# A change to a kernel

A Trainium2 kernel in Tile. Each change is traced through the code before it is run; then its result is given, and at the end why.

## The inputs

From the reference program:

~~~python
D_MODEL = 1024
BATCH = 1
SEQ = 2048
DEPTH = 1
N_META = 16
D_SSM = D_MODEL // 2
D_POOL = D_MODEL - D_SSM
SSM_GROUP = 16
SSM_GROUPS = D_SSM // SSM_GROUP
SSM_STATE = 64
POOL_WINDOWS = (2, 4, 8, 16)
POOL_GROUPS = len(POOL_WINDOWS)
POOL_GROUP_DIM = D_POOL // POOL_GROUPS
D_FF = ((8 * D_MODEL // 3 + 255) // 256) * 256
STEP_MIN = 1e-3
STEP_MAX = 1e-1
EPS = 1e-6
_first_inputs = first_inputs
_narrow_inputs = first_inputs
CHUNK = 64
D_MIX = D_MODEL
D_ATT = D_MIX // 2
N_ATT_HEADS = 8
ATT_HEAD_DIM = D_ATT // N_ATT_HEADS
LEFT_CHUNKS = 8
BAND = (LEFT_CHUNKS + 1) * CHUNK
REL_CLIP = 128
D_GLA_V = D_MIX - D_ATT
N_GLA_HEADS = 4
D_GLA_K = D_GLA_V // 2
GLA_HEAD_K = D_GLA_K // N_GLA_HEADS
GLA_HEAD_V = D_GLA_V // N_GLA_HEADS
GLA_LOW_RANK = 16
GLA_TAU = 16.0
D_PLE = 256
LN_EPS = 1e-5
RMS_EPS = 1e-6
DEEPNORM_ALPHA = (2.0 * DEPTH) ** 0.25
DEEPNORM_BETA = (8.0 * DEPTH) ** -0.25
D_IN_PROJ = 4 * D_ATT + 2 * D_GLA_K + 2 * D_GLA_V + GLA_LOW_RANK
def setup_inputs(seed=0):
    out = dict(first_inputs(seed))
    for name, value in second_inputs(seed + 1).items():
        if name != "x":
            out[name + "_2"] = value
    return out
def setup_inputs(seed=0):
    import zlib
    import numpy as np
    out = dict(_drawn_inputs(seed))
    spreads = {}
    factors = {}
    for name, (base, spread) in spreads.items():
        noise = np.random.default_rng([zlib.crc32(name.encode()), seed]).standard_normal(out[name].shape)
        drawn = base * np.exp(spread * noise) if base else spread * noise
        out[name] = __import__('jax').numpy.asarray(drawn.astype(out[name].dtype))
    for name, factor in factors.items():
        out[name] = (out[name] * factor).astype(out[name].dtype)
    return out
~~~

## The kernel

This version passes the check below. Parts that the changes do not touch are left out, as marked.

~~~python
from contextlib import ExitStack
import concourse.bass as bass
import concourse.tile as tile
from concourse import mybir
F32 = mybir.dt.float32
F32R = mybir.dt.float32r
I32 = mybir.dt.int32
AF = mybir.ActivationFunctionType
ALU = mybir.AluOpType
PSUM = bass.MemoryType.PSUM
D = 1024
KT = 8
S = 2048
NMETA = 16
L = S + NMETA
BLOCKS = ((0, 400), (400, 384), (784, 384), (1168, 384), (1552, 256), (1808, 256))
NBLK = len(BLOCKS)
NB = 400
T = 8
NCH = L // T
NCR = S // T
# ... lines 22 to 24 left out
NFF = 22
EPS = 1e-6
LN_EPS = 1e-5
# ... lines 28 to 30 left out
class Build:
# ... lines 32 to 35 left out
    def tt(self, o, x, y, op, eng=None):
        return (eng or self.dve).tensor_tensor(out=o, in0=x, in1=y, op=op)
    def ts(self, o, x, s1, op0, s2=None, op1=None, eng=None):
        kw = {} if op1 is None else {"op1": op1}
        (eng or self.dve).tensor_scalar(out=o, in0=x, scalar1=s1, scalar2=s2, op0=op0, **kw)
    def stt(self, o, x, s, y, op0, op1):
        return self.dve.scalar_tensor_tensor(out=o, in0=x, scalar=s, in1=y, op0=op0, op1=op1)
    def fn(self, o, x, func, **kw):
        return self.act.activation(out=o, in_=x, func=func, **kw)
    def load(self, o, i):
        self.nc.sync.dma_start(out=o, in_=i)
    def store(self, o, i):
        self.nc.scalar.dma_start(out=o, in_=i)
    def rstd(self, p, ps, n, scale, eps, name, bufs=1, keep=None):
        v = (keep or p).tile([128, n], F32, tag=name, name=name, bufs=bufs)
        self.ts(v, ps, scale, ALU.mult, eps, ALU.add)
        return self.rsqrt(p, v, n)
    def rsqrt(self, p, v, n):
        y = p.tile([128, n], F32, tag="rs_y", name="rs_y")
        self.fn(y, v, AF.Abs_reciprocal_sqrt)
        t = p.tile([128, n], F32, tag="rs_t", name="rs_t")
        self.tt(t, y, y, ALU.mult)
        self.stt(t, t, -0.5, v, ALU.mult, ALU.mult)
        self.stt(v, t, 1.5, y, ALU.add, ALU.mult)
        return v
    def load_raw(self, wp, src, shape, keep=None, eng=None):
        if keep is not None and keep is self.fin:
            raw = keep.tile(shape, F32, tag=f"wr{shape[1]}", name="wr", bufs=1)
        else:
            raw = wp.tile(shape, F32, tag="wr", name="wr", bufs=2)
        self.load(raw, src)
        return raw, wp, shape, keep, eng
    def split_w(self, raw, wp, shape, keep=None, eng=None):
        if shape[1] == 2 and not keep:
            t = self.w2.tile([128, 2, 2, 128], F32R, tag="w2", name="w2")
            hi, lo = t[:, 0], t[:, 1]
            self.fn(hi, raw, AF.Copy)
            self.tt(lo, raw, hi.bitcast(F32), ALU.subtract, eng=eng or self.pool)
# ... lines 74 to 80 stand in the diff
                    ctx.enter_context(self.tc.issue_after(i.ins))
            return self.split_in(raw, keep or wp, shape, bufs, n, eng)
    def split_in(self, raw, p, shape, bufs, n, eng):
        hi = p.tile(shape, F32R, tag="wh" + n, name="wh", bufs=bufs)
        self.fn(hi, raw, AF.Copy)
        lo = p.tile(shape, F32R, tag="wl" + n, name="wl", bufs=bufs)
        self.tt(lo, raw, hi.bitcast(F32), ALU.subtract, eng=eng or self.pool)
# ... lines 88 to 103 stand in the diff
                    for m in range(n - 16 and 16, n):
                        yield a[src][m], sh, None, None
                else:
                    for i in range(4):
                        yield a[src][i // 2, i % 2], [128, 4, n], None, None
        def gate(m, keep=None):
            yield a["w_ple_gate_2"][m], sh, keep, self.dve if m % 2 else None
            yield a["w_ple_2"][m], [128, 2, 128], keep, self.dve
        for b in range(4):
            for m in range(8):
                yield a["w_out_2"][m], sh, None, self.dve if m % 2 else None
                if b == 3 and m >= 3:
                    yield from gate(m, self.fin)
            for m in range(8 if b < 3 else 3):
                yield from gate(m)
    def get_w(self, ahead=1):
        def more():
            d = next(self.w_all, None)
            if d is not None:
                self.w_raw.append(self.load_raw(self.wp, *d))
            return bool(self.w_raw)
        while len(self.w_next) < 1 + ahead and (self.w_raw or more()):
            self.w_next.append(self.split_w(*self.w_raw.pop(0)))
        if not self.w_raw:
            more()
        return self.w_next.pop(0)
    def mm3(self, ps, hi, lo, xh, xl, first=True, last=True):
        n = len(hi)
        for k in range(n):
            self.pe.matmul(ps, lhsT=hi[k], rhs=xh[k], start=(first and k == 0), stop=False)
            self.pe.matmul(ps, lhsT=hi[k], rhs=xl[k], start=False, stop=False)
            self.pe.matmul(ps, lhsT=lo[k], rhs=xh[k], start=False, stop=(last and k == n - 1))
    def tree(self, p, sq, n, eng, tag):
        t4 = p.tile([128, 4, n], F32, tag=tag + "4", name="t4")
        eng.tensor_tensor(out=t4, in0=sq[:, 0:4], in1=sq[:, 4:8], op=ALU.add)
        eng.tensor_tensor(out=t4[:, 0:2], in0=t4[:, 0:2], in1=t4[:, 2:4], op=ALU.add)
        t1 = p.tile([128, n], F32, tag=tag + "1", name="t1")
        eng.tensor_tensor(out=t1, in0=t4[:, 0], in1=t4[:, 1], op=ALU.add)
        return t1
    def run(self):
        tc, a = self.tc, self.a
# ... lines 145 to 151 stand in the diff
                                    ("gg_d", [512, S], F32), ("gv_d", [S, 528], F32), ("mix_d", [D, S], F32)):
                setattr(self, name, dram.tile(shape, dt, name=name))
            const = self.const = ctx.enter_context(tc.tile_pool(name="const", bufs=1))
            self.vec = {}
# ... lines 156 to 164 left out
    def phase_mix(self):
# ... lines 166 to 177 left out
        with ExitStack() as ctx:
            sp = self.sp = ctx.enter_context(tc.tile_pool(name="ssm", bufs=1))
            psx = self.psx = ctx.enter_context(tc.tile_pool(name="psx", bufs=2, space=PSUM))
            xp = ctx.enter_context(tc.tile_pool(name="xa", bufs=1, side="right"))
# ... lines 182 to 234 left out
        t0, n = BLOCKS[b]
# ... lines 236 to 246 left out
        sc = xp.tile([128, 4, 128], F32, tag="vp", name="pw_sc", bufs=3)
# ... lines 248 to 273 left out
        t0, n = BLOCKS[b]
# ... lines 275 to 290 left out
        t0 = BLOCKS[b][0]
# ... lines 292 to 298 left out
        tiles = self.tiles_of(b)
        t0, n = BLOCKS[b]
# ... lines 301 to 304 left out
        ps = psa.tile([128, NB], F32, tag="acc", name="r1_ps")
# ... lines 306 to 312 left out
        hi, lo = w
        t0, n = BLOCKS[b]
        ps = psa.tile([128, NB], F32, tag="acc", name="acc")[:, 0:n]
        ks = range(KT)
# ... lines 317 to 326 left out
        ps = psa.tile([128, 512], F32, tag="acc", name="acc")
# ... lines 328 to 337 left out
        ps = psa.tile([128, 4, 128], F32, tag="acc", name="band_ps")
# ... lines 339 to 343 left out
        pt = xp.tile([128, 4, 128], F32, tag="vp", name="vp", bufs=3)
        self.fn(pt, ps, AF.Copy)
        yield
        ps2 = psa.tile([128, 4, 128], F32, tag="acc", name="pw_ps")
# ... lines 348 to 351 left out
        t0 = (i - 1) * 128
# ... lines 353 to 355 left out
        tt, ts, stt = self.tt, self.ts, self.stt
        def pt(name, shape=None):
            return sp.tile(shape or [128, G], F32, name=name)
        def tmp(name, shape=None, bufs=1):
            return self.st_.tile(shape or [128, G], F32, tag="tmp_" + name, name="tmp_" + name, bufs=bufs)
        pc = {}
# ... lines 362 to 381 left out
        lr, li, step, mag, ang = pt("lr"), pc["lam_im"], pt("step"), pt("mag"), pt("ang")
# ... lines 383 to 398 left out
        r2 = tmp("r2")
# ... lines 400 to 408 left out
            def tl(i):
                t = self.st_.tile([128, full], F32, tag=f"cm{tg}{i}", name=f"cm{i}")[:, 0:n]
                return t if len(shape) == 2 else t.rearrange("p (g w) -> p g w", w=shape[2])
# ... lines 412 to 444 left out
        nr, t1, t2, den = tmp("nr"), tmp("n1"), tmp("n2"), tmp("den")
# ... lines 446 to 471 left out
        for _ in range(3):
# ... lines 473 to 527 left out
    def sl(self, name, shape, bufs=2):
        return self.sp.tile(shape, F32, tag=name, name=name, bufs=bufs)
    def ssm_build(self, bt):
        psx, a, tl = self.psx, self.a, self.sl
        tt, pool, dve = self.tt, self.pool, self.dve
# ... lines 533 to 549 left out
        ps = psx.tile([128, GB, 128], F32, tag="y", name="m1t_ps")
# ... lines 551 to 554 left out
        ps = psx.tile([16, GB, 128], F32, tag="y", name="k_ps")
# ... lines 556 to 586 left out
    def ssm_run(self, bt):
        psx, tt, pool = self.psx, self.tt, self.pool
        def tl(name, shape, bufs=2):
            return self.sr.tile(shape, F32, tag=name, name=name, bufs=bufs)
# ... lines 591 to 596 left out
        for g in range(GB):
# ... lines 598 to 621 left out
            th = tl("th", [128, NCR])
# ... lines 623 to 627 left out
    def split(self, o_hi, o_lo, x, eng=None):
        self.fn(o_hi, x, AF.Copy)
        self.tt(o_lo, x, o_hi.bitcast(F32), ALU.subtract, eng=eng or self.pool)
    def add_sq(self, s, x, first, eng=None):
        if first:
            self.fn(s, x, AF.Square)
            return
        t = self.tmp("sq", 2)
# ... lines 636 to 641 stand in the diff
        lo = self.tp.tile([128, 512], F32R, tag="rr" if self.fp is not None and self.tot_n % 2 else "rs_t", name="sl")
        self.fn(hi, s, AF.Copy)
        self.tt(lo, s, hi.bitcast(F32), ALU.subtract)
        self.pe.matmul(ps, lhsT=self.ones_r, rhs=hi, start=True, stop=False)
        self.pe.matmul(ps, lhsT=self.ones_r, rhs=lo, start=False, stop=True)
        return ps
# ... lines 648 to 653 stand in the diff
            self.tp = ctx.enter_context(tc.tile_pool(name="tmp", bufs=1, side="right"))
            self.wp = ctx.enter_context(tc.tile_pool(name="wring", bufs=2, side="right"))
            self.xr = [x0, ctx.enter_context(tc.tile_pool(name="xring1", bufs=20, side="right"))]
            self.x_n = 0
            self.g2s = self.tp.tile([128, 4], F32, name="g2s")
            self.ts(self.g2s, self.vec["ssm_norm_g"], 0.5, ALU.mult)
# ... lines 660 to 679 stand in the diff
            self.ps_v = ctx.enter_context(tc.tile_pool(name="psv", bufs=2, space=PSUM))
            with tc.tile_pool(name="att", bufs=1) as self.ap_, tc.tile_pool(name="gla", bufs=1) as self.gp, \
                    tc.tile_pool(name="pss", bufs=1, space=PSUM) as self.ps_s, \
                    tc.tile_pool(name="pst", bufs=2, space=PSUM) as self.ps_t:
# ... lines 684 to 691 left out
                xs = self.proj_in(1)
# ... lines 693 to 696 left out
                self.stage, self.rate = 3, 2.4
                self.drain(0)
                self.drain(1)
                self.out_block(1, self.out_block(0, self.out_in(0, 0), 1))
                self.drain(2)
                xin = self.out_block(2, self.out_in(2, 0), 3)
# ... lines 703 to 708 stand in the diff
    def xtile(self, at=None):
# ... lines 710 to 890 stand in the diff
    def pump(self, n=1.0):
        self.credit = min(self.credit + n * self.rate, 3.0)
        while self.credit >= 1 and self.fill and self.fill[0][0] <= self.stage:
            self.credit -= 1
# ... lines 895 to 918 left out
        hi, lo = w
# ... lines 920 to 924 left out
    def load_x(self, src, cols, n=KT, k0=0, at=None):
        xs = []
        for k in range(k0, n):
            raw = self.tmp("raw", 4)
            self.load(raw, src[k * 128:(k + 1) * 128, cols])
            x = self.xtile(at)
            self.fn(x[0], raw, AF.Copy)
            self.tt(x[1], raw, x[0].bitcast(F32), ALU.subtract)
            xs.append(x)
        return xs
    def proj_in(self, half):
        return [self.load_x(self.h2_d, slice(half * 1024 + i * 512, half * 1024 + i * 512 + 512)) for i in range(2)]
    def evac(self):
# ... lines 938 to 944 stand in the diff
        t0 = half * 1024
        def tokens(src, n, done):
            for cb in range(2):
                ws = [self.get_w(), self.get_w(0)]
                for t in range(8):
# ... lines 950 to 952 left out
                    for k in range(KT):
                        whi, wlo = ws[k // 4]
                        xh, xl = x[k][0][:, c], x[k][1][:, c]
                        self.pe.matmul(pt, lhsT=xh, rhs=whi[:, k % 4], start=(k == 0), stop=False)
                        self.pe.matmul(pt, lhsT=xh, rhs=wlo[:, k % 4], start=False, stop=False)
# ... lines 958 to 963 stand in the diff
            for e in range(2):
                self.fn(o[:, :, e, e], pv[:, :, e], AF.Copy)
            for e in range(2):
                self.tt(o[:, :, e, 1 - e], pv[:, :, e], o[:, :, e, e].bitcast(F32), ALU.subtract)
            self.store(self.vh_d[t:t + 128, cb * 512:(cb + 1) * 512], o.rearrange("p j e x d -> p (j e x d)").bitcast(F32))
# ... lines 969 to 977 left out
        for dst, tiles, scale in ((("q", 4, -0.125), ("k", 4, 1.0)),
# ... lines 979 to 981 left out
            for m in range(tiles):
                w = self.get_w()
                for i in range(2):
                    pt = self.ps_p.tile([128, 512], F32, tag="p", name="pt")
                    self.mmp(pt, w, xs[i])
                    r, c = slice(m * 128, m * 128 + 128), slice(t0 + i * 512, t0 + i * 512 + 512)
                    if dst in "qk":
                        hi, lo = (self.evac().bitcast(F32R) for _ in range(2))
                        self.fn(hi, pt, AF.Copy, scale=scale)
# ... lines 991 to 996 stand in the diff
                        self.fn(o, pt, AF.Copy, scale=scale)
# ... lines 998 to 1008 stand in the diff
            self.store(self.eb_d[:, h * 768:(h + 1) * 768], e[:, 0:768])
    def att_setup(self):
        p = self.ap_
        self.PT = [[p.tile([128, 4, 128], F32R, name=f"pt{n}{i}") for i in range(3)] for n in "hl"]
        for pt in self.PT:
# ... lines 1014 to 1022 left out
                bias = p.tile([128, 640], F32, tag="bias", name="bias", bufs=2)
# ... lines 1024 to 1078 left out
        rs = p.tile([128, 1], F32, tag="rsm", name="rsm", bufs=4)
# ... lines 1080 to 1083 left out
    CHUNKS = (((0, 1), (1, 1), (0, 0), None), ((0, 2), (1, 2), (0, 3), (1, 3)), (None, (1, 5), (0, 4), (1, 4)))
    def att_turn(self, cur, ch):
        blocks = cur[6]
        xs = [x for x in range(4) if self.CHUNKS[ch][x] in blocks]
# ... lines 1088 to 1090 left out
        tp = self.ps_t.tile([128, 4, 128], F32, tag="t", name="tp")
# ... lines 1092 to 1094 left out
        hi, lo = self.PT[0][ch], self.PT[1][ch]
# ... lines 1096 to 1100 left out
        pv = self.ps_v.tile([128, 256], F32, tag="v", name="pv")
# ... lines 1102 to 1109 left out
        hi, lo = slice(e * 64, e * 64 + 64), slice(64 - e * 64, 128 - e * 64)
        tmp = self.tmp("sq", 2)[:, 0:256]
# ... lines 1112 to 1152 left out
        nxt = self.gla_gates(*units[0])
# ... lines 1154 to 1169 left out
    def gl_tile(self, name, shape=None, bufs=1):
        return self.gp.tile(shape or [128, 256], F32, tag=name, name=name, bufs=bufs)
    def gla_gates(self, nb, hp):
        tl, tt = self.gl_tile, self.tt
# ... lines 1174 to 1191 left out
        self.fn(az, z, AF.Abs, bias=b)
        self.ts(mn, z, b, ALU.add, 0.0, ALU.min)
        self.fn(az, az, AF.Exp, scale=-1.0)
        self.fn(az, az, AF.Ln, bias=self.ones[:, 0:1])
# ... lines 1196 to 1199 left out
        self.fn(eL, Lc, AF.Exp, scale=1.0 / 16)
        self.fn(en, Lc, AF.Exp, scale=-1.0 / 16)
# ... lines 1202 to 1204 left out
        self.fn(ed, ed, AF.Exp, scale=1.0 / 16)
# ... lines 1206 to 1209 left out
        tl, tt = self.gl_tile, self.tt
# ... lines 1211 to 1218 left out
        tt(kp, k, eL, ALU.mult, eng=self.pool)
        tt(ed, k, ed, ALU.mult, eng=self.pool)
# ... lines 1221 to 1224 left out
        tp = self.ps_t.tile([128, 2, 64], F32, tag="t", name="ktps")
# ... lines 1226 to 1229 left out
        at, kt = self.attm[pr % 2], self.ktp[pr % 2]
# ... lines 1231 to 1241 left out
        at, kt = x
# ... lines 1243 to 1267 left out
        sq = self.tmp("sq", 2)
        self.fn(sq, O.rearrange("p a b -> p (a b)"), AF.Square)
        ps = self.total(sq, self.ps_v, "v", 2)
        rr = self.rstd(self.tp, ps, 512, 1.0 / 128, EPS, "rr")
        gg, gt = self.tmp("raw", 4), self.tmp("raw", 4)
# ... lines 1273 to 1275 left out
        self.fn(gt, gg, AF.Tanh, scale=0.5)
# ... lines 1277 to 1288 left out
    def out_block(self, b, xin, nxt=None):
        a, vec = self.a, self.vec
        c = slice(b * 512, b * 512 + 512)
        x2, pp = self.out_in(b, 1)
        xs = xin + x2
        rr, xin, kept = [], None, []
# ... lines 1295 to 1316 left out
        for m in range(KT):
# ... lines 1318 to 1322 left out
            if m == 5 and nxt is not None:
                self.drain(nxt)
                xin = self.out_in(nxt, 0)
        n = self.out_norm(b, res)
        self.todo = [[n], [n], [n]]
# ... lines 1328 to 1337 left out
        pt = self.ps_p.tile([128, n], F32, tag="p", name="pg")
        self.mmp(pt, w, [(x[0][:, cs], x[1][:, cs]) for x in rr])
        th = self.tmp("t", 2)[:, 0:n]
# ... lines 1341 to 1344 left out
        self.last = ia, self.stt(r, th, 0.5, r, ALU.mult, ALU.add)
    def last_gates(self, c, rr, pp, ws):
        N = 256
        norms = []
        tiles = [self.x1("res", 0).bitcast(F32) for _ in range(KT)]
        for m in range(3):
            self.out_gate(m, self.get_w(), self.get_w(), rr, pp, tiles[m], slice(0, 512))
        for part in range(2):
            cs = slice(part * N, part * N + N)
            res = [t[:, cs] for t in tiles]
            sz = self.fin.tile([128, N], F32, tag="sz", name="sz", bufs=1)
# ... lines 1356 to 1369 left out
        for _ in range(2):
            next(norms[1], None)
    def last_norm(self, cols, h, pm, N, last):
        vec, p = self.vec, self.fin
        mz = p.tile([128, N], F32, tag="mz", name="mz", bufs=1)
        self.ts(mz, pm, 1.0 / D, ALU.mult)
        pv = self.ps_n.tile([128, N], F32, tag="v", name="pv", bufs=2)
        for k in range(KT):
            self.tt(h[k], h[k], mz, ALU.subtract, eng=self.pool if k % 3 == 2 else self.dve)
            sq = p.tile([128, N], F32, tag="sq", name="sq", bufs=3)
# ... lines 1380 to 1384 left out
                    sq0, sv = sq, p.tile([128, N], F32, tag="sv", name="sv", bufs=1)
# ... lines 1386 to 1397 left out
        vec = self.vec
        sz = self.tmp("s", 2)
# ... lines 1400 to 1402 left out
        ps = self.total(sz, self.ps_v, "v", 2)
        mz, sv = self.tmp("s", 2), self.tmp("s", 2)
# ... lines 1405 to 1409 left out
        ps = self.total(sv, self.ps_v, "v", 2)
# ... lines 1411 to 1416 left out
def layouts(i):
# ... lines 1418 to 1425 left out
    def w(m):
        K,N=m.shape
# ... lines 1428 to 1473 left out
~~~

## The check

Each version is built for the chip and then run in the instruction-level simulator with its race detector on. The run must end, and the outputs must be finite and agree with the reference within bounds. A version can fail by a data race, a semaphore race, a deadlock, NaN or inf, wrong values, a read of memory that it has not written, or a refusal by the build. The simulator fills memory that was never written with NaN and refuses most reads of bytes that still belong to an earlier tile. Tile gives a tile its slot at its first write; tiles of one tag take their slots in the order in which the code first writes them, while other ready work may be reordered; a deadlock over slots is found when the kernel is built. The race detector takes semaphore waits and drains, with what follows from them, as order. Queue order serves between TensorE's matmuls and transposes, except in the row-tile case below; on another engine it does not order a compute instruction's write after an earlier compute instruction's read, whatever the distance. It also counts as data races, when nothing orders them, two engines on one PSUM bank and 32-partition quadrant, reads included; two matmuls from different row tiles of one tiling mode into one bank and quadrant; and two Pool instructions in which different Q7 cores both read or both write the same 16 partitions, the cores being counted from each operand's start partition. A wait on an engine's compute instruction covers its earlier compute instructions. Most reads of SBUF or PSUM bytes last written under another tensor's name are refused, padding included.

## Change 1, to the kernel above

~~~diff
--- before.py
+++ after.py
@@ -74,7 +74,7 @@
             return hi, lo
         bufs, n = wp.bufs, ""
         if keep:
-            bufs, n = (2, "") if keep is self.fp else (5, str(shape[1]))
+            bufs, n = 5, str(shape[1])
         with ExitStack() as ctx:
             if keep is not None and keep is self.fin:
                 for i in self.last:
@@ -88,16 +88,18 @@
         return hi, lo
     def load_w(self, *d, **k):
         return self.split_w(*self.load_raw(*d, **k))
-    def weights(self):
+    def weights(self, stage):
         a, sh = self.a, [128, KT, 128]
-        for _ in range(4):
-            for m in range(8):
-                yield a["w_out"][m], sh, None, self.dve
+        if stage == "out":
+            for _ in range(3):
+                for m in range(8):
+                    yield a["w_out"][m], sh, None, None if m % 2 else self.dve
+            return
         for _ in range(2):
             for j in range(NFF):
-                yield a["w_gate"][j], sh, None, None
-                yield a["w_up"][j], sh, None, None
-                yield a["w_down"][j], sh, self.fp, None
+                yield a["w_down"][j], sh, None, None
+        if stage == "down0":
+            return
         for _ in range(2):
             for src, n in (("w_av", 256), ("w_in_2", 16), ("w_gv", 264), ("w_in_2", 20)):
                 if src == "w_in_2":
@@ -145,7 +147,8 @@
         with ExitStack() as ctx:
             dram = ctx.enter_context(tc.tile_pool(name="dram", bufs=1, space=bass.MemoryType.DRAM))
             for name, shape, dt in (("u_d", [4, T, 128, NCH], F32), ("yp_d", [512, S], F32), ("ys_d", [4, T, 128, NCR], F32),
-                                    ("h1_d", [D, S], F32), ("h2_d", [D, S], F32), ("r2_d", [2, 512], F32),
+                                    ("h1_d", [D, S], F32), ("h2_d", [D, S], F32), ("r2_d", [4, 512], F32),
+                                    ("h3_d", [D, S], F32), ("hh_d", [4, NFF, 128, 512], F32), ("hl_d", [4, NFF, 128, 512], F32),
                                     ("eb_d", [128, 8 * 768], F32), ("qh_d", [512, S], F32), ("ql_d", [512, S], F32),
                                     ("kh_d", [512, S], F32), ("kl_d", [512, S], F32), ("vh_d", [S, 1024], F32),
                                     ("ag_d", [512, S], F32), ("gq_d", [256, S], F32), ("gk_d", [256, S], F32),
@@ -636,6 +639,8 @@
         self.fn(t, x, AF.Square)
         self.tt(s, s, t, ALU.add, eng=eng or self.pool)
     def total(self, s, psp=None, tag="st", bufs=1):
+        if psp is None and self.ffn:
+            tag, bufs = "ps", 8
         ps = (psp or self.ps).tile([128, 512], F32, tag=tag, name="st", bufs=bufs)
         hi = self.tp.tile([128, 512], F32R, tag="sq", name="sq", bufs=2)
         self.tot_n += 1
@@ -648,6 +653,7 @@
     def phase_main(self):
         tc = self.tc
         self.tot_n, self.credit, self.rate, self.fill, self.todo, self.ev_n = 0, 0.0, 0.0, [], [], 0
+        self.bg, self.ffn = [], False
         self.fp = self.fin = None
         with ExitStack() as ctx:
             x0 = ctx.enter_context(tc.tile_pool(name="xring0", bufs=16, side="right"))
@@ -660,20 +666,48 @@
             self.hb = self.tp.tile([128, KT], F32, name="hb")
             self.ts(self.hb, self.vec["b_ple_gate_2"], 0.5, ALU.mult)
             self.r2, self.acc = {}, {}
-            self.w_all, self.w_raw, self.w_next = self.weights(), [], []
+            self.w_all, self.w_raw, self.w_next = self.weights("out"), [], []
             with tc.tile_pool(name="ffn", bufs=1) as self.fp:
-                with tc.tile_pool(name="psf", bufs=2, space=PSUM) as self.ps:
+                self.xr.append(self.fp)
+                with tc.tile_pool(name="psf", bufs=8, space=PSUM) as self.ps:
+                    self.ffn = True
                     self.w_next.append(self.get_w(0))
-                    self.xin = self.mix_in(2)
-                    for b, nxt in ((2, 3), (3, 0), (0, 1), (1, None)):
-                        self.mix_out(b, nxt)
-                    self.ffn_half(0)
-                    self.bias_table()
-                    self.ffn_half(1)
+                    self.xm = {b: [None] * KT for b in range(4)}
+                    for part in (1, 0):
+                        ins = [self.mix_in(b, part) for b in (0, 1)]
+                        for n in range(3) if part else ():
+                            for g in ins:
+                                next(g, None)
+                        self.bg = ins
+                        self.run_bg()
+                        if part:
+                            start = self.mix_start()
+                    self.bg = [self.mix_in(b, part) for b in (2, 3) for part in (1, 0)]
+                    self.mix_out((0, 1), start)
+                    self.run_bg()
+                    self.bg = [self.gu_in(0)]
+                    self.mix_out((2,), steps=1)
+                    self.mix_out((3,), steps=1, last=True)
+                    self.run_bg()
+                    for half in range(2):
+                        self.bg = [self.norm(0), self.norm(1)] if half else []
+                        self.gu_half(half)
+                        self.run_bg()
+                        if half == 0:
+                            self.bias_table()
+                            self.bg = [self.gu_in(1)]
+                        else:
+                            self.bg = [self.proj_in_steps()]
+                        self.down(half)
+                        self.run_bg()
+                    self.ffn = False
                 with tc.tile_pool(name="psp0", bufs=4, space=PSUM) as self.ps_p, \
                         tc.tile_pool(name="pst0", bufs=2, space=PSUM) as self.ps:
+                    self.bg = [self.norm(2), self.norm(3)]
                     xs = self.xs1
                     self.proj_half(0, 0, xs)
+                    self.run_bg()
+                self.xr.pop()
             self.fp = None
             self.w2 = ctx.enter_context(tc.tile_pool(name="w2", bufs=1))
             self.ps_p = ctx.enter_context(tc.tile_pool(name="psp", bufs=2, space=PSUM))
@@ -703,6 +737,11 @@
             with tc.tile_pool(name="fin", bufs=1) as self.fin, tc.tile_pool(name="psn", bufs=2, space=PSUM) as self.ps_n:
                 self.out_block(3, xin)
     def x1(self, name, at=None):
+        if self.ffn and at is None:
+            n = self.x_n % 56
+            p, bufs = (self.xr[0], 16) if n < 16 else (self.xr[1], 20) if n < 36 else (self.xr[2], 20)
+            self.x_n += 1
+            return p.tile([128, 512], F32R, tag="x", name=name, bufs=bufs)
         p = self.xr[self.x_n % 36 >= 16 if at is None else at]
         self.x_n += 1
         return p.tile([128, 512], F32R, tag="x", name=name)
@@ -710,181 +749,299 @@
         return self.x1("xh", at), self.x1("xl", at)
     def tmp(self, tag, bufs=1, name=None):
         return self.tp.tile([128, 512], F32, tag=tag, name=name or tag, bufs=bufs)
-    def mix_in(self, b):
+    def bg_step(self, n=1):
+        while n and self.bg:
+            if next(self.bg[0], None) is None:
+                self.bg.pop(0)
+            else:
+                n -= 1
+    def run_bg(self):
+        while self.bg:
+            self.bg_step()
+    def halves(self, x, f, eng=None):
+        self.fn(x[0], f, AF.Copy)
+        self.tt(x[1], f, x[0].bitcast(F32), ALU.subtract, eng=eng)
+    def mix_in(self, b, part):
         t0 = b * 512
-        xs, rs = [None] * 8, {}
-        for part in (1, 0):
-            s = self.tmp("s", 2)
-            for k in range(4):
-                raw = self.tmp("raw", 4)
-                kk = k + 4 * part
-                xs[kk] = x = self.xtile()
-                if part:
-                    self.load(raw, self.yp_d[k * 128:(k + 1) * 128, t0:t0 + 512])
-                    hi, lo, rv = x[0], x[1], raw
-                    g = self.vec["pool_norm_g"][:, k:k + 1]
-                else:
-                    self.load(raw.rearrange("p (t c) -> p t c", t=T),
-                              self.ys_d[k, :, :, t0 // T:t0 // T + 64].rearrange("t p c -> p t c"))
-                    hi, lo = (t.rearrange("p (c t) -> p c t", t=T) for t in x)
-                    rv = raw.rearrange("p (t c) -> p c t", t=T)
-                    g = self.g2s[:, k:k + 1]
-                self.fn(hi, rv, AF.Copy, scale=g)
-                self.stt(lo, rv, g, hi.bitcast(F32), ALU.mult, ALU.subtract)
-                self.add_sq(s, raw, k == 0)
-            rs[part] = s
-        return xs, rs
-    def mix_stat(self, rs, i):
-        for part in (1, 0):
-            s = rs[part]
-            if not part:
-                sn = self.tmp("sq", 2)
-                self.dve.tensor_copy(out=sn.rearrange("p (c t) -> p t c", t=T), in_=s.rearrange("p (t c) -> p t c", t=T))
-                s = sn
-            ps = self.total(s)
-            rs[part] = self.fp.tile([128, 512], F32, tag="hl", name="rs", bufs=5)
-            self.ts(rs[part], ps, 1.0 / (512.0 if part else 2048.0), ALU.mult, EPS, ALU.add)
-        for part in (1, 0):
-            self.rsqrt(self.tp, rs[part], 512)
-    def mix_out(self, b, nxt):
+        xs, raws, s = [], [], self.tmp("s", 2)
+        for k in range(4):
+            x = self.xtile()
+            raw = self.fp.tile([128, 512], F32, tag=("hh", "hl")[k % 2], name="yr", bufs=3)
+            if part:
+                self.load(raw, self.yp_d[k * 128:(k + 1) * 128, t0:t0 + 512])
+            else:
+                self.load(raw.rearrange("p (t c) -> p t c", t=T),
+                          self.ys_d[k, :, :, t0 // T:t0 // T + 64].rearrange("t p c -> p t c"))
+            self.add_sq(s, raw, k == 0)
+            xs.append(x)
+            raws.append(raw)
+        yield 1
+        r = self.tmp("t", 2)
+        ps = self.total(s)
+        by_c = lambda t: t.rearrange("p (c t) -> p c t", t=T)
+        sc = 1.0 / (512.0 if part else 2048.0)
+        if part:
+            self.ts(r, ps, sc, ALU.mult, EPS, ALU.add)
+        else:
+            self.ts(r.rearrange("p (c t) -> p t c", t=T), ps.rearrange("p (t c) -> p t c", t=T), sc, ALU.mult, EPS, ALU.add)
+        self.rsqrt(self.tp, r, 512)
+        for k in range(4):
+            f = raws[k] if part else self.tmp("raw", 4)
+            if part:
+                self.stt(f, f, self.vec["pool_norm_g"][:, k:k + 1], r, ALU.mult, ALU.mult)
+            else:
+                self.stt(by_c(f), raws[k].rearrange("p (t c) -> p c t", t=T), self.g2s[:, k:k + 1], by_c(r),
+                         ALU.mult, ALU.mult)
+            self.halves(xs[k], f)
+            self.xm[b][k + 4 * part] = xs[k]
+            if k == 1:
+                yield 1
+        yield 1
+    def mix_mm(self, ps, w, b, part):
+        ks = range(4 * part, 4 * part + 4)
+        x = self.xm[b]
+        self.mm3(ps, [w[0][:, k] for k in ks], [w[1][:, k] for k in ks], [x[k][0] for k in ks], [x[k][1] for k in ks],
+                 first=part == 1, last=part == 0)
+    def mix_ps(self):
+        return self.ps.tile([128, 512], F32, tag="ps", name="mo", bufs=8)
+    def mix_start(self):
+        out = []
+        for m in range(2):
+            w = self.get_w(0 if m else 1)
+            pss = [self.mix_ps() for _ in range(2)]
+            for i in range(2):
+                self.mix_mm(pss[i], w, i, 1)
+            out.append((w, pss))
+        return out
+    def mix_out(self, bs, start=(), steps=8, last=False):
         a = self.a
-        half, i = b // 2, b % 2
-        t0 = b * 512
-        x, rs = self.xin
-        if half == 0:
-            self.acc[i] = self.fp.tile([128, KT, 512], F32, tag="hacc", name="hacc", bufs=2)
-        ss = self.fp.tile([128, 512], F32, tag="s2", name="s2", bufs=1)
+        ss = [self.fp.tile([128, 512], F32, tag="nh", name="ss", bufs=2) for _ in bs]
         for m in range(8):
-            hi, lo = self.get_w()
-            ps = [None, None]
-            for part in (1, 0):
-                ps[part] = self.ps.tile([128, 512], F32, tag="d" if m % 3 == 2 else "gu"[part], name="mo",
-                                        bufs=3 if m % 3 == 2 else 2)
-                ks = range(4 * part, 4 * part + 4)
-                self.mm3(ps[part], [hi[:, k] for k in ks], [lo[:, k] for k in ks], [x[k][0] for k in ks], [x[k][1] for k in ks])
-            if m == 0 and b == 2:
-                self.mix_stat(rs, i)
-            if nxt is not None and m == 1:
-                self.xin = self.mix_in(nxt)
-            if nxt is not None and m == 6:
-                self.mix_stat(self.xin[1], i)
-            xr = self.tmp("raw", 4)
-            self.load(xr, a["x"][m * 128:(m + 1) * 128, NMETA + t0:NMETA + t0 + 512])
-            h = self.acc[i][:, m] if half == 0 else self.tmp("t", 2)
-            t = self.fp.tile([128, 512], F32, tag="hh", name="t", bufs=5)
-            self.tt(t, ps[1], rs[1], ALU.mult)
-            self.tt(h, ps[0], rs[0], ALU.mult)
-            self.tt(xr, xr, t, ALU.add, eng=self.pool)
-            self.tt(h, h, xr, ALU.add)
-            if half:
-                self.store(self.h1_d[m * 128:(m + 1) * 128, t0:t0 + 512], h)
-            self.add_sq(ss, h, m == 0)
-        r = self.r2[i] = self.rstd(self.tp, self.total(ss), 512, 1.0 / D, EPS, "rb", 2, self.fp)
-        if half:
-            self.store(self.r2_d[i:i + 1], r[0:1])
-    def ffn_in(self, half):
-        xs = [[], []]
+            w, pss = start[m] if m < len(start) else (self.get_w(), [self.mix_ps() for _ in bs])
+            for i, b in enumerate(bs):
+                for part in (1, 0)[m < len(start):]:
+                    self.mix_mm(pss[i], w, b, part)
+                c = slice(b * 512, b * 512 + 512)
+                xr, h = self.tmp("raw", 4), self.tmp("t", 2)
+                self.load(xr, a["x"][m * 128:(m + 1) * 128, NMETA + c.start:NMETA + c.stop])
+                self.tt(h, pss[i], xr, ALU.add)
+                self.store(self.h1_d[m * 128:(m + 1) * 128, c], h)
+                self.add_sq(ss[i], h, m == 0)
+            if (m or not start) and m < steps:
+                self.bg_step()
+        if last:
+            self.gu_prime()
+        for i, b in enumerate(bs):
+            r = self.rstd(self.tp, self.total(ss[i]), 512, 1.0 / D, EPS, "rr")
+            self.store(self.r2_d[b:b + 1], r[0:1])
+    def gu_in(self, half):
+        r = []
         for i in range(2):
-            t0 = half * 1024 + i * 512
+            t = self.fp.tile([128, 512], F32, tag="ls", name="r2", bufs=3)
+            self.load(t, self.r2_d[2 * half + i:2 * half + i + 1].to_broadcast([128, 512]))
+            r.append(t)
+        self.xg = {p: [] for p in (1, 2, 6, 5, 7, 3, 4)}
+        g = self.vec["norm2_g"]
+        for k in range(4):
+            x = {p: self.xtile() for p in self.xg}
+            four = []
+            for kk, i in ((k, 0), (k, 1), (k + 4, 0), (k + 4, 1)):
+                t0 = half * 1024 + i * 512
+                f = self.tmp("raw", 4)
+                self.load(f, self.h1_d[kk * 128:(kk + 1) * 128, t0:t0 + 512])
+                self.stt(f, f, g[:, kk:kk + 1], r[i], ALU.mult, ALU.mult)
+                four.append(f)
+            b11, b12, b21, b22 = four
+            t1 = self.tmp("t", 2)
+            self.tt(t1, b12, b11, ALU.subtract)
+            self.halves(x[1], b11)
+            self.halves(x[2], b21)
+            self.tt(b11, b22, t1, ALU.subtract)
+            self.halves(x[6], b11, self.pool)
+            self.halves(x[5], t1)
+            self.tt(b12, b22, b12, ALU.subtract)
+            self.halves(x[7], b12)
+            self.halves(x[3], b22, self.pool)
+            self.tt(b21, b21, b11, ALU.subtract)
+            self.halves(x[4], b21)
+            for p in x:
+                self.xg[p].append(x[p])
+            yield 1
+    def gu_raw(self, j):
+        g = self.wp.tile([128, KT, 128], F32, tag="wr", name="wr", bufs=2)
+        u = self.fp.tile([128, KT, 128], F32, tag="wru", name="wru", bufs=2)
+        self.load(g, self.a["w_gate"][j])
+        self.load(u, self.a["w_up"][j])
+        return g, u
+    def gu_w(self, j):
+        rg, ru = self.gu_raws.pop(0)
+        if j + 1 < NFF:
+            self.gu_raws.append(self.gu_raw(j + 1))
+        w = self.gw = {}
+        lo4, hi4 = slice(0, 4), slice(4, 8)
+        def put(p, q, h, l_):
+            w[p] = (h[:, lo4], l_[:, lo4])
+            if q:
+                w[q] = (h[:, hi4], l_[:, hi4])
+        put(1, 2, *self.split_in(rg, self.wp, [128, KT, 128], 2, "", None))
+        self.tt(ru[:, lo4], rg[:, lo4], ru[:, lo4], ALU.subtract, eng=self.pool)
+        yield 1
+        s2 = self.tmp("sq", 2).rearrange("p (a b) -> p a b", a=4)
+        self.tt(s2, ru[:, hi4], ru[:, lo4], ALU.subtract)
+        th = self.fp.tile([128, 4, 128], F32R, tag="wth", name="wth", bufs=1)
+        tl = self.fp.tile([128, 4, 128], F32R, tag="wtl", name="wtl", bufs=1)
+        self.halves((th, tl), s2)
+        put(6, None, th, tl)
+        self.tt(rg[:, lo4], rg[:, lo4], s2, ALU.add)
+        self.tt(rg[:, hi4], rg[:, hi4], s2, ALU.subtract)
+        yield 1
+        sh = self.fp.tile([128, KT, 128], F32R, tag="wsh", name="wsh", bufs=1)
+        sl = self.fp.tile([128, KT, 128], F32R, tag="wsl", name="wsl", bufs=1)
+        self.halves((sh, sl), rg)
+        put(5, 3, sh, sl)
+        yield 1
+        put(7, 4, *self.split_in(ru, self.wp, [128, KT, 128], 2, "", None))
+        yield 1
+    def gu_prime(self):
+        self.gu_raws = [self.gu_raw(0)]
+        for _ in self.gu_w(0):
+            pass
+    def gu_half(self, half):
+        def product(ps, p, first, last):
+            hi, lo = w[p]
+            x = self.xg[p]
+            ks = range(4)
+            for k in ks:
+                for n, (l_, r_) in enumerate(((hi, 0), (hi, 1), (lo, 0))):
+                    self.pe.matmul(ps, lhsT=l_[:, k], rhs=x[k][r_], start=(first and k == n == 0),
+                                   stop=(k == 3 and n == 2), skip_group_check=True)
+        def bank(name):
+            return self.ps.tile([128, 512], F32, tag="ps", name=name, bufs=8)
+        def gated(g):
+            th = self.tmp("raw", 4)
+            self.fn(th, g, AF.Tanh, scale=0.5)
+            self.stt(th, th, 1.0, g, ALU.add, ALU.mult)
+            return th
+        def put(i, h):
+            hh = self.fp.tile([128, 512], F32R, tag="hh", name="hh", bufs=3)
+            hl = self.fp.tile([128, 512], F32R, tag="hl", name="hl", bufs=3)
+            self.split(hh, hl, h)
+            self.store(self.hh_d[2 * half + i, j], hh.bitcast(F32))
+            self.store(self.hl_d[2 * half + i, j], hl.bitcast(F32))
+        for j in range(NFF):
+            w = self.gw
+            nw = self.gu_w(j + 1) if j + 1 < NFF else iter(())
+            pa, pb = bank("pa"), bank("pb")
+            product(pa, 1, True, False)
+            s1 = self.tmp("t", 2)
+            self.fn(s1, pa, AF.Copy)
+            product(pb, 2, True, True)
+            self.tt(s1, pb, s1, ALU.add)
+            h0 = gated(s1)
+            next(nw, None)
+            product(pa, 6, False, False)
+            s2 = self.tmp("t", 2)
+            self.fn(s2, pa, AF.Copy)
+            pc = bank("pc")
+            product(pc, 5, True, False)
+            p5 = self.tmp("raw", 4)
+            self.fn(p5, pc, AF.Copy)
+            next(nw, None)
+            product(pa, 7, False, False)
+            self.tt(p5, pa, p5, ALU.add)
+            product(pc, 3, False, True)
+            self.tt(s2, pc, s2, ALU.add)
+            h1 = gated(s2)
+            next(nw, None)
+            self.tt(h1, h1, p5, ALU.mult)
+            put(1, h1)
+            self.bg_step()
+            product(pa, 4, False, True)
+            self.tt(h0, pa, h0, ALU.mult)
+            put(0, h0)
+            next(nw, None)
+            self.bg_step()
+            if j == NFF - 1:
+                self.w_all = self.weights(f"down{half}")
+                self.w_next.append(self.get_w(0))
+    def down(self, half):
+        for i in range(2):
+            b = 2 * half + i
+            c = slice(b * 512, b * 512 + 512)
+            pss = []
+            for j in range(NFF):
+                hh = self.fp.tile([128, 512], F32R, tag="hh", name="hh", bufs=3)
+                hl = self.fp.tile([128, 512], F32R, tag="hl", name="hl", bufs=3)
+                self.load(hh.bitcast(F32), self.hh_d[b, j])
+                self.load(hl.bitcast(F32), self.hl_d[b, j])
+                hi, lo = self.get_w()
+                for m in range(KT):
+                    if j == 0:
+                        pss.append(self.ps.tile([128, 512], F32, tag="ps", name="dn", bufs=8))
+                    self.mm3(pss[m], [hi[:, m]], [lo[:, m]], [hh], [hl], first=j == 0, last=j == NFF - 1)
+                if i or j > 1:
+                    self.bg_step()
+            if i and half == 0:
+                self.gu_prime()
+            for m in range(KT):
+                h = self.tmp("raw", 4)
+                self.load(h, self.h1_d[m * 128:(m + 1) * 128, c])
+                self.stt(h, pss[m], 0.5, h, ALU.mult, ALU.add)
+                self.store(self.h3_d[m * 128:(m + 1) * 128, c], h)
+    def proj_in_steps(self):
+        self.ffn, self.x_n, self.xs1 = False, 20, []
+        self.ffn = True
+        for i in range(2):
+            xs = []
             for k in range(KT):
-                if half == 0:
-                    src = self.acc[i][:, k]
-                else:
-                    src = self.tmp("raw", 4)
-                    self.load(src, self.h1_d[k * 128:(k + 1) * 128, t0:t0 + 512])
-                x = self.xtile()
-                g = self.vec["norm2_g"][:, k:k + 1]
-                self.fn(x[0], src, AF.Copy, scale=g)
-                self.stt(x[1], src, g, x[0].bitcast(F32), ALU.mult, ALU.subtract)
-                xs[i].append(x)
-        return xs
-    def ffn_half(self, half):
-        a = self.a
-        xs = self.ffn_in(half) if half == 0 else self.xs1
-        ks = range(KT)
-        hid, wd = {}, {}
-        GF = 2
-        def down(j0):
-            for i in range(2):
-                for m in range(KT):
-                    pt = self.ps.tile([128, 512], F32, tag="d", name="dn", bufs=3)
-                    js = range(j0, j0 + GF)
-                    self.mm3(pt, [wd[j][0][:, m] for j in js], [wd[j][1][:, m] for j in js],
-                             [hid[j, i][0] for j in js], [hid[j, i][1] for j in js])
-                    d = self.acc[i][:, m]
-                    self.stt(d, pt, 0.5, d, ALU.mult, ALU.add)
-        for j in range(NFF):
-            wg, wu = self.get_w(), self.get_w()
-            for i in range(2):
-                x = xs[i]
-                r2 = self.r2[i]
-                pg = self.ps.tile([128, 512], F32, tag="g", name="pg")
-                self.mm3(pg, [wg[0][:, k] for k in ks], [wg[1][:, k] for k in ks], [x[k][0] for k in ks], [x[k][1] for k in ks])
-                self.step()
-                pu = self.ps.tile([128, 512], F32, tag="u", name="pu")
-                self.mm3(pu, [wu[0][:, k] for k in ks], [wu[1][:, k] for k in ks], [x[k][0] for k in ks], [x[k][1] for k in ks])
-                gt = self.tmp("t", 2)
-                self.tt(gt, pg, r2, ALU.mult)
-                th = self.tmp("raw", 4)
-                self.fn(th, gt, AF.Tanh, scale=0.5)
-                self.stt(th, th, 1.0, gt, ALU.add, ALU.mult)
-                self.tt(th, th, r2, ALU.mult, eng=self.pool)
-                self.tt(th, th, pu, ALU.mult)
-                hh = self.fp.tile([128, 512], F32R, tag="hh", name="hh", bufs=5)
-                hl = self.fp.tile([128, 512], F32R, tag="hl", name="hl", bufs=5)
-                self.split(hh, hl, th)
-                hid[j, i] = (hh, hl)
-                self.step()
-            if j % GF == 0 and j:
-                if half == 1 and j == GF:
-                    self.load_acc()
-                down(j - GF)
-            wd[j] = self.get_w()
-            if j == NFF - 1:
-                if half == 0:
-                    for i in range(2):
-                        r = self.r2[i] = self.fp.tile([128, 512], F32, tag="rb", name="rb", bufs=2)
-                        self.load(r, self.r2_d[i:i + 1].to_broadcast([128, 512]))
-                self.xs1 = self.proj_in(0) if half else self.ffn_in(1)
-        down(NFF - GF)
-        n = [self.block_norm(2 * half + i, self.acc[i]) for i in range(2)]
-        for g in n:
-            next(g)
-        self.todo = [n[:1], n[1:], n[:1], n[1:]]
-    def load_acc(self):
-        for i in range(2):
-            t = self.acc[i] = self.fp.tile([128, KT, 512], F32, tag="hacc", name="hacc", bufs=2)
-            self.load(t, self.h1_d.rearrange("(k p) t -> p k t", p=128)[:, :, 1024 + i * 512:1536 + i * 512])
-    def block_norm(self, b, h):
+                n = 20 + i * 16 + 2 * k
+                xs += self.load_x(self.h2_d, slice(i * 512, i * 512 + 512), k + 1, k, int(n % 36 >= 16))
+                yield 1
+            self.xs1.append(xs)
+    def norm(self, b):
         vec = self.vec
-        def tl():
-            return self.fp.tile([128, 512], F32, tag="ls", name="ls", bufs=4)
-        sq, sz = tl(), tl()
+        gf = vec["final_norm_g"]
+        c = slice(b * 512, b * 512 + 512)
+        def tile(k):
+            t = self.fp.tile([128, 512], F32, tag="nh", name="nh", bufs=2)
+            self.load(t, self.h3_d[k * 128:(k + 1) * 128, c])
+            return t
+        sq, sz = self.tmp("s", 2), self.tmp("s", 2)
         for k in range(KT):
-            self.add_sq(sq, h[:, k], k == 0)
-            self.fn(h[:, k], h[:, k], AF.Copy, scale=vec["final_norm_g"][:, k:k + 1])
+            h = tile(k)
+            self.add_sq(sq, h, k == 0)
             if k:
-                self.tt(sz, h[:, 0] if k == 1 else sz, h[:, k], ALU.add)
-        yield
-        mz = self.total(sz)
-        mt = self.fp.tile([128, 512], F32, tag="s2", name="s2", bufs=1)
-        self.ts(mt, mz, 1.0 / D, ALU.mult)
-        r = self.rstd(self.tp, self.total(sq), 512, 1.0 / D, EPS, "ls", 4, self.fp)
-        sv = tl()
+                self.stt(sz, h, gf[:, k:k + 1], sz, ALU.mult, ALU.add)
+            else:
+                self.ts(sz, h, gf[:, 0:1], ALU.mult)
+            if k % 2:
+                yield 1
+        mt = self.fp.tile([128, 512], F32, tag="ls", name="mt", bufs=3)
+        self.ts(mt, self.total(sz), 1.0 / D, ALU.mult)
+        r = self.rstd(self.tp, self.total(sq), 512, 1.0 / D, EPS, "ls", 3, self.fp)
+        yield 1
+        sv = self.tmp("s", 2)
         for k in range(KT):
-            self.tt(h[:, k], h[:, k], mt, ALU.subtract)
-            self.add_sq(sv, h[:, k], k == 0)
-        yield
+            z = tile(k)
+            self.stt(z, z, gf[:, k:k + 1], mt, ALU.mult, ALU.subtract)
+            self.add_sq(sv, z, k == 0)
+            if k % 2:
+                yield 1
         pv = self.total(sv)
-        self.tt(sv, r, r, ALU.mult)
-        self.tt(sv, sv, pv, ALU.mult)
-        s = self.rstd(self.tp, sv, 512, 1.0 / D, LN_EPS, "s2", 1, self.fp)
+        sr = self.tmp("s", 2)
+        self.tt(sr, r, r, ALU.mult)
+        self.tt(sr, sr, pv, ALU.mult)
+        s = self.rstd(self.tp, sr, 512, 1.0 / D, LN_EPS, "ls", 3, self.fp)
         self.tt(s, s, r, ALU.mult)
+        yield 1
         for k in range(KT):
-            o = h[:, k]
-            self.stt(o, o, vec["ln_in_g_2"][:, k:k + 1], s, ALU.mult, ALU.mult)
-            self.fn(o, o, AF.Identity, bias=vec["ln_in_b_2"][:, k:k + 1])
-            self.store(self.h2_d[k * 128:(k + 1) * 128, b * 512:(b + 1) * 512], o)
+            z = tile(k)
+            self.stt(z, z, gf[:, k:k + 1], mt, ALU.mult, ALU.subtract)
+            self.stt(z, z, vec["ln_in_g_2"][:, k:k + 1], s, ALU.mult, ALU.mult)
+            self.fn(z, z, AF.Identity, bias=vec["ln_in_b_2"][:, k:k + 1])
+            self.store(self.h2_d[k * 128:(k + 1) * 128, c], z)
+            if k % 2:
+                yield 1
     def step(self):
         for g in self.todo.pop(0) if self.todo else ():
             next(g, None)
@@ -938,7 +1095,7 @@
         self.ev_n += 1
         if self.fp is not None:
             tag = "hh" if self.ev_n % 2 else "hl"
-            return self.fp.tile([128, 512], F32, tag=tag, name=tag, bufs=5)
+            return self.fp.tile([128, 512], F32, tag=tag, name=tag, bufs=3)
         return self.tmp("s", 2) if self.ev_n % 4 < 2 else self.tmp("t", 2)
     def proj_half(self, half, part, xs):
         a = self.a
@@ -958,6 +1115,8 @@
                         self.pe.matmul(pt, lhsT=xl, rhs=whi[:, k % 4], start=False, stop=(k == KT - 1))
                     self.pump(0.5)
                     done(cb, t0 + t * 128, pt)
+                    if half == part == 0:
+                        self.bg_step()
         def put_v(cb, t, pt):
             o = self.evac().bitcast(F32R).rearrange("p (j e x d) -> p j e x d", j=2, e=2, x=2)
             pv = pt.rearrange("p (j e d) -> p j e d", j=2, e=2)
@@ -991,6 +1150,8 @@
                         self.stt(lo, pt, scale, hi.bitcast(F32), ALU.mult, ALU.subtract)
                         self.store(getattr(self, dst + "h_d")[r, c], hi.bitcast(F32))
                         self.store(getattr(self, dst + "l_d")[r, c], lo.bitcast(F32))
+                        if half == part == 0:
+                            self.bg_step()
                         continue
                     o = self.evac()
                     if i:
@@ -998,11 +1159,9 @@
                     else:
                         self.ts(o, pt, scale, ALU.mult)
                     self.store(getattr(self, dst)[r, c], o)
-                if half == part == 0:
-                    self.step()
     def bias_table(self):
         for h in range(8):
-            e = self.fp.tile([128, 1024], F32, tag="wh", name="e", bufs=2)
+            e = self.fp.tile([128, KT, 128], F32, tag="wru", name="e", bufs=2).rearrange("p a b -> p (a b)")
             self.load(e[:, 511:768], self.a["rel_rev"][:, h])
             self.ts(e[:, 511:768], e[:, 511:768], -1.0, ALU.mult)
             self.dve.tensor_copy(out=e[:, 0:511], in_=e[:, 511:512].to_broadcast([128, 511]))
~~~

### Trace

1. The diff, hunk by hunk.
 - `split_w`: kept weights now always use 5 buffers and a suffix.
 - `weights(stage)`: stage "out" yields 24 `w_out` tiles; the "down" stages yield `w_down` twice per half.
 - `run`: `r2_d` grows to 4 rows; `h3_d`, `hh_d` and `hl_d` are new DRAM tiles.
 - `total`: under `self.ffn` it takes PSUM tag "ps", 8 buffers.
 - `phase_main`: one PSUM tag of 8 banks, background generators `self.bg`, and the pool `fp` appended to `self.xr`.
 - `x1`: a ring of 56 slots (16, 20, and 20 in `fp`).
 - `mix_in` becomes a generator, with raws in `fp` tags "hh"/"hl", `bufs=3`.
 - `mix_out`, `gu_in`, `gu_w`, `gu_half` and `down` form a seven-product gate/up scheme, with the hidden values passing through DRAM.
 - `norm` re-reads `h3_d`; `evac` has "hh"/"hl" at 3; `bias_table` uses tag "wru".

2. Space in `fp`, in KiB per partition.
 - Before: hh 10, hl 10, hacc 32, s2 2, rb 4, ls 8, wh 8, wl 8: 82.
 - After: x 40, hh 6, hl 6, nh 4, ls 6, wru 8, wth 2, wtl 2, wsh 4, wsl 4: 82.
 The printed parts of the pool do not grow. PSUM: "ps" takes 8 buffers of `[128, 512]` F32, 2 KiB each, which is exactly the 8 banks the Trainium skill's PSUM page gives per partition. The other PSUM pools printed inside `phase_main` open after `psf` closes.

3. The first background work in `phase_main`, by hand. For `part` = 1, `ins = [self.mix_in(0, 1), self.mix_in(1, 1)]`, called g0 and g1. Then `for n in range(3) if part else ():` with `for g in ins: next(g, None)`. The trace order is g0 up to its first yield, g1 up to its first yield, g0 second piece, g1 second piece, and so on.

4. The first piece of g0. `s` is tag "s", slot 1 of 2. The four raws use `tag=("hh", "hl")[k % 2] ... bufs=3`:
 - k=0: hh tile 1.
 - k=1: hl tile 1.
 - k=2: hh tile 2.
 - k=3: hl tile 2.
 `self.add_sq(s, raw, k == 0)` writes `s` directly at k=0. At k=1, 2, 3 it takes `t = self.tmp("sq", 2)`, giving sq tiles 1, 2, 3, each a Square of its raw. The raws are appended to `raws` and are still needed: `f = raws[k] if part else ...` reads and rewrites them after `r` exists.

5. The first piece of g1.
 - k=0: hh tile 3.
 - k=1: hl tile 3, sq tile 4.
 - k=2: hh tile 4, sq tile 5.
 - k=3: hl tile 4, sq tile 6.
 Tag "hh" has three slots, and tiles 1, 2 and 3 hold them. Nothing earlier in this pool uses "hh", since `fp` has just been opened. So the load of hh tile 4 must wait until tile 1, 2 or 3 is released. Question: can one of them be released without g1's k=2?

6. Releases of hh 1 and 2. Their last accesses are `self.stt(f, f, ..., r, ALU.mult, ALU.mult)` and `self.halves(xs[k], f)` in g0's second and third pieces. These need `r`, from `self.rsqrt(self.tp, r, 512)`, after `ps = self.total(s)`. In `total`, `hi = self.tp.tile([128, 512], F32R, tag="sq", name="sq", bufs=2)` is filled from `s` and feeds both matmuls. So `r` needs `hi`, in the same pool and tag as the squares of `add_sq`. In code order this `hi` is sq tile 7, after g1's tiles 4, 5 and 6.

7. Could the scheduler run g0's second piece ahead while hh 4 waits? Other ready work may be reordered, but tiles of one tag are first written in code order. sq tile 7 cannot be first written before sq tile 5. sq tile 5 is the Square of g1's raw at k=2, which is hh tile 4, and that has no slot. The cycle is:
 - the load of hh 4 waits for the release of hh 1 or 2;
 - that release waits for `r` of g0;
 - `r` waits for `hi`, sq tile 7;
 - sq tile 7 comes after sq tile 5;
 - sq tile 5 reads hh 4.
 The remaining exit, hh 3, is g1's own raw 0. It is read by g1's stt and `halves` after g1's `total`, whose input `s` needs sq tile 5 as well. No exit remains. Tag "hl" repeats the pattern: hl 4 waits on hl 1 to 3, and sq tile 6 reads hl 4.

8. Does some other order spare it? If g0 were traced to its end before g1, its `hi` would come before g1's squares in tag "sq", so hh 1 and 2 could be released without g1, but the `range(3)` loop forces the interleave for `part` = 1. For `part` = 0 the loop is `()`, and `run_bg` takes the generators one after another, so no such cycle forms there. In the later `self.bg` lists `bg_step` advances only `self.bg[0]`, so again one generator is live. The cycle belongs to this one loop and does not depend on timing.

9. x ring at the same point: g0 and g1 take 16 x tiles of 56, and the next part another 16, so 32 are held with no wait. Not part of the cycle.

10. Seven-product algebra, with A11, A12 the gate halves and A21, A22 the up halves. `ru[:, lo4]` becomes A11 − A21 (S3); `s2` = A22 − S3 (S2); `rg[:, lo4]` = A11 + S2 (S1); `rg[:, hi4]` = A12 − S2 (S4). On the x side, `t1` is b12 − b11, product 6 uses b22 − t1, 7 uses b22 − b12, and 4 uses b21 − T2. Bank `pa` goes P1, then P1+P6, then +P7, then +P4 with the sign already in x[4], giving up for block 0. `p5` = U3 + P5 is up for block 1; `s2` = U2 + P5 + P3 is gate for block 1; `s1` = P1 + P2 is gate for block 0. The values are right.

11. Reads of `pa` between products: the Copy into `s1` reads bank `pa` while `product(pb, 2, ...)` writes another bank, and `product(pa, 6, ...)` follows by a tracked dependency. The PSUM page allows a synchronised read in the middle of a group. Only product 1 starts `pa`, and 5 starts `pc`, so the later products accumulate. No conflict.

12. `hh_d`, `hl_d`, `h3_d` and `r2_d` rows are stored before their loads: `gu_half` stores all `j` for both `i`, and `down` follows. For `r2_d`, `mix_out` stores rows 0 and 1 before `gu_in(0)` starts, and rows 2 and 3 before `gu_in(1)`. These close.

13. Weighing: steps 5 to 7 give a slot cycle at the first background work of `phase_main`, fixed by trace order and found when the kernel is built, so it comes before any value is computed. Nothing else checked fails. The remaining doubt is whether the same-tag order holds strictly between two different uses of "sq". As stated for Tile it does. The forecast is a deadlock over slots at build.

Verdict before the run: it deadlocks (chance of passing: 10 in 100).

### Result

The version deadlocked.

~~~text
DeadlockException: Deadlock detected!
Tile yr_4228 (needed by I-4229, InstDMACopy from kernel.py::46) is waiting for a slot of tag 'hh' of pool 'ffn' (bufs=3); all of that tag's slots are held by yr_4189, yr_4201, yr_4216.
Tile yr_4235 (needed by I-4236, InstDMACopy from kernel.py::46) is waiting for a slot of tag 'hl' of pool 'ffn' (bufs=3); all of that tag's slots are held by yr_4194, yr_4208, yr_4221.
Tile wru_6132 (needed by I-6134, InstDMACopy from kernel.py::46) is waiting for a slot of tag 'wru' (without tag= or offset=, a tile's tag is its name) of pool 'ffn' (bufs=2); all of that tag's slots are held by wru_5965, wru_5969.
Tile wr_4583 (needed by I-4584, InstDMACopy from kernel.py::46) is waiting for a slot of tag 'wr' (without tag= or offset=, a tile's tag is its name) of pool 'wring' (bufs=2); all of that tag's slots are held by wr_4298, wr_4577.
Tile wh_4573 (needed by I-4574, InstActivation from kernel.py::44) is waiting for a slot of tag 'wh' (without tag= or offset=, a tile's tag is its name) of pool 'wring' (bufs=2); all of that tag's slots are held by wh_4180, wh_4294.
If the tiles on a line above must be live at the same time, raise bufs= for their tag or give some of them another tag.
  line 1629, in kernel: with tile.TileContext(nc, schedule_with_timeline_sim=True) as tc:
~~~

## Trying a fix

Steps 5 to 7 found this fault: `yr_4228` and `yr_4235` are hh and hl tile 4, `bufs=3`, and the six holders are tiles 1 to 3. The repair must hold eight raws at once; idle tag "ls" supplies two slots without more space.

~~~diff
--- before.py
+++ after.py
@@ -767,5 +767,5 @@
         for k in range(4):
             x = self.xtile()
-            raw = self.fp.tile([128, 512], F32, tag=("hh", "hl")[k % 2], name="yr", bufs=3)
+            raw = self.fp.tile([128, 512], F32, tag=("hh", "hl", "ls")[(k + b) % 3], name="yr", bufs=3)
             if part:
                 self.load(raw, self.yp_d[k * 128:(k + 1) * 128, t0:t0 + 512])
~~~

Block 0 takes hh, hl, ls, hh and block 1 takes hl, ls, hh, hl: three, three and two tiles, all within three slots. "ls" keeps its size, so `fp` stays at 82 KiB. Its next user, `gu_in`, starts after `run_bg` has ended every `mix_in`. The x ring wraps onto block 0 only after `mix_out((0, 1), start)`. The other waits look like consequences. The risk is a race or wrong value that the deadlock hid. Chance of passing: 77 in 100.

The patched version passed the check.

The run confirms that the deadlock is gone and that nothing behind it fails the check; the patched version was not run on a chip. The patch cures the fault for the check and keeps the interleave, giving up only the separation of "ls" from the raws. "The repair must hold eight raws at once" is too strong: by step 8, ending block 0 before block 1 in the `range(3)` loop would also serve.

## Why change 1 failed

The deciding rule is stated with the check: tiles of one tag are first written in code order. When every slot of a tag is held by a tile whose release needs a later first write in a second tag, and an earlier first write in that second tag waits for one of those slots, none of them is freed. The part of the cycle through "sq" is likely, since the message does not name that tag. The "wr", "wh" and "wru" lines are likely later tiles stalled behind it.

Before the change, `mix_in` kept no raw until its statistic: `hi`, `lo` and the square were made from each `raw` at once, out of `self.tmp("raw", 4)`, and `mix_stat` later read only the sums.

On a chip. The build stops while the instructions are being ordered, so no program exists and nothing reaches a chip.

The trace in hindsight. The forecast was right. Steps 4 to 7 decided it, and their counts hold. The stop speaks for the strict order between two uses of "sq" that step 13 doubted, though the message does not print that tag. Step 2's totals recount to 82 KiB each. The patched version passed with the interleave and the order of the squares unchanged, so slots for the raws were all that was missing.

To carry over. When generators that share a small tile tag are interleaved, count the tiles live across all first pieces against `bufs`. Then check whether the release of any one needs a later first write in a tag that another generator already queued for.
